# A change to a kernel

A Trainium2 kernel in raw Bass. Each change is traced through the code before it is run; then its result is given, and at the end why.

## The inputs

From the reference program:

~~~python
D_MODEL = 1024
BATCH = 1
SEQ = 512
DEPTH = 1
CTX_LEN = 256
GRID_W = 64
N_HEADS = 16
N_KV_HEADS = 4
GROUP = N_HEADS // N_KV_HEADS
HEAD_DIM = D_MODEL // N_HEADS
ATTN_WIDTH = N_HEADS * HEAD_DIM
KV_WIDTH = N_KV_HEADS * HEAD_DIM
WINDOW = 128
Q_BLOCK = 128
ROPE_BASE = 10000.0
CONV_WIDTH = D_MODEL
CONV_SIZE = 3
N_EXPERTS = 16
EXPERT_FF = D_MODEL
CAPACITY_FACTOR = 2
N_MOD = 6
IN_WIDTH = ATTN_WIDTH + 2 * KV_WIDTH + 3 * CONV_WIDTH + 2 * D_MODEL
EPS = 1e-6
NEG_INF = -1e30
GMLP_WIDTH = 768
GMLP_GROUPS = 4
GMLP_GROUP_DIM = GMLP_WIDTH // GMLP_GROUPS
GMLP_CHUNK = 128
HEAD_DIM_2 = 64
HEADS_PER_GROUP = 4
DILATED_GROUPS = ((128, 1), (512, 4), (2048, 16))
N_ATTN_GROUPS = 3
N_ATTN_HEADS = N_ATTN_GROUPS * HEADS_PER_GROUP
ATTN_WIDTH_2 = N_ATTN_HEADS * HEAD_DIM_2
ATTN_OUT_WIDTH = HEADS_PER_GROUP * HEAD_DIM_2
ATTN_BLOCK = 128
ROPE_THETA = 500000.0
ROT_DIM = HEAD_DIM_2 // 4
N_BRANCHES = 2
D_FF = 2816
CONV_WIDTH_2 = 3
_drawn_inputs = setup_inputs
def setup_inputs(seed=0):
    out = dict(first_inputs(seed))
    for name, value in second_inputs(seed + 1).items():
        if name != "x":
            out[name + "_2"] = value
    return out
def setup_inputs(seed=0):
    import zlib
    import numpy as np
    out = dict(_drawn_inputs(seed))
    spreads = {}
    factors = {'ctx': 3.696,
     'norm1_g': 5.212,
     'attn_sink': 8.0,
     'norm2_g': 6.415,
     'mix_norm_g_2': 4.801,
     'gmlp_norm_g_2': 8.0,
     'ffn_norm_g_2': 11.121,
     'conv_b_2': 31.946,
     'final_norm_g_2': 8.07}
    for name, (base, spread) in spreads.items():
        noise = np.random.default_rng([zlib.crc32(name.encode()), seed]).standard_normal(out[name].shape)
        drawn = base * np.exp(spread * noise) if base else spread * noise
        out[name] = jnp.asarray(drawn.astype(out[name].dtype))
    for name, factor in factors.items():
        out[name] = (out[name] * factor).astype(out[name].dtype)
    return out
~~~

## The kernel

This version passes the check below. Parts that the changes do not touch are left out, as marked.

~~~python
from contextlib import ExitStack
import numpy as np
import concourse.bass as bass
from concourse import mybir
P = 128
T = 512
D = 1024
L = 256
NE = 16
CAP = 64
FF = 2816
F32 = mybir.dt.float32
# ... lines 13 to 39 left out
    def tick(self, key, by=1):
# ... lines 41 to 53 left out
    def wait_ge(self, signal, key):
        if self.counting:
            return
        value = signal.value[key]
        if self.met.get(signal.name, 0) < value:
            self.met[signal.name] = value
            self.e.wait_ge(signal.sem, value)
class Slab:
    def __init__(self, key, sources, nk, cols, slot, place, before, after):
        self.key, self.sources, self.nk, self.cols, self.slot = key, sources, nk, cols, slot
        self.raw = place[:, 0:nk * cols].rearrange("p (k n) -> p k n", n=cols)
        self.flat = place[:, 0:nk * cols]
        self.before, self.after, self.turn = before, after, None
# ... lines 67 to 72 left out
def emit(nc, a, out, top):
# ... lines 74 to 81 left out
    S = {}
    for name in (
# ... lines 84 to 88 left out
        "v_lo v_take v_norm v_put v_soft v_turn v_rope v_conv v_mod v_set v_trig v_route v_gather v_expert "
# ... lines 90 to 92 left out
        S[name] = Signal(name, top.enter_context(nc.semaphore(name)))
    ps = top.enter_context(nc.psum_tensor("ps", [P, 8 * 512], F32))
    def bank(b, lo=0, hi=512):
        return ps[:, b * 512 + lo:b * 512 + hi]
# ... lines 97 to 210 left out
    hls = [[b[:, lo:lo + 512].rearrange("p (i m) -> p i m", m=P) for lo in (0, 512)] for b in (hl, Yh, Yl)]
# ... lines 212 to 264 left out
    hfhv, hflv = chunks(hfh[:, :]), chunks(hfl[:, :])
    as_ = at("as_", 2 * 514, F32, sq + 27648)
    av = as_[:, :].rearrange("p (m t) -> p m t", t=514)
    ac = at("ac", 1024, F32, sq + 28680)
    acv = chunks(ac[:, :])
    otok = at("otok", 4096, F32, sq + 8192)
    ov = otok[:, :].rearrange("p (i d) -> p i d", d=D)
    slabs, splits, last_in, in_ring, last_split = {}, [], {}, [], {}
    w_mod, w_in, w_in2 = a["w_mod"][0], a["w_in"][0], a["w_in_2"][0]
    def rows(w, k0, nk, c0, cols):
        return w[k0 * P:(k0 + nk) * P, c0:c0 + cols].rearrange("(k p) n -> p k n", p=P)
    def slab(key, sources, nk, cols, slot=None, place=None, after=(), split=True):
        if slot is None:
            n = len(in_ring) % 4
            in_ring.append(key)
            slot, place = f"ring{n}", ring[n]
        s = slabs[key] = Slab(key, sources, nk, cols, slot, place, last_in.get(slot), after)
        last_in[slot] = s
# ... lines 283 to 289 stand in the diff
    def piece(key, w, k0, nk, c0, cols=256, split=True, slot=None, place=None):
        slab(key, [(0, cols, rows(w, k0, nk, c0, cols))], nk, cols, slot, place, split=split)
    early = [4, 0, 5, 1, 6, 2, 7, 3]
    early_places = [("md0", md[0]), ("md1", md[1]), ("md2", md[2]), ("ring2", ring[2])]
    piece("k", w_in, 0, 8, 1024)
    for j, n in enumerate(early):
        piece(("mod", n), w_mod, 0, 8, 256 * n, 256, False, *early_places[j % 4])
        if j == 1:
            piece("v", w_in, 0, 8, 1280)
    in_ring.append(None)
    fills = [("q", 0, 0)]
    piece(("q", 0, 0), w_in, 0, 8, 0, P)
    n = 8
    for g in range(4):
        piece(("q", g, 1), w_in, 0, 8, 256 * g + P, P)
        fills.append(("q", g, 1))
        for j in (0, 2, 1):
            piece(("mod", n), w_mod, 0, 8, 256 * n, split=False)
            n += 1
            if j == 1 and g < 3:
                piece(("q", g + 1, 0), w_in, 0, 8, 256 * (g + 1), P)
                fills.append(("q", g + 1, 0))
            piece(("conv", g, j), w_in, 0, 8, 1536 + 1024 * j + 256 * g)
            fills.append(("conv", g, j))
# ... lines 314 to 334 left out
        slot, place, after = turns[(len(slabs) - first) % len(turns)]
        pairs = w[0][e][2 * k * P:(2 * k + 2) * P, :].rearrange("(p k) n -> p k n", k=2)
        slab((which, e, k), [(0, 1024, pairs)], 2, 1024, slot, place, after, split=False)
# ... lines 338 to 367 left out
        piece(("wo2", n), a["w_out_2"][0], 0, 8, 256 * n)
    for half in range(2):
        o0 = 1408 * half
        for n in range(6):
            w = 256 if n < 5 else 128
            piece(("up", half, n), wup, 0, 8, o0 + 256 * n, w)
            piece(("val", half, n), wup, 0, 8, FF + o0 + 256 * n, w)
        for n in range(4):
            piece(("dn", half, n, 0), wdn, 11 * half, 6, 256 * n)
            piece(("dn", half, n, 1), wdn, 11 * half + 6, 5, 256 * n)
    def after_split(s):
        return splits[s.turn + 1] if s.turn + 1 < len(splits) else None
    where, final = {}, {}
    def hi_lo(s):
        n = s.nk * s.cols
        return [h[:, 0:n].rearrange("p (k n) -> p k n", n=s.cols) for h in s.halves]
    first_second = slabs[("u2", 0)].turn
    def split_free(s):
# ... lines 386 to 391 stand in the diff
        k = 4 * it + (0, 2, 3, 4)[place]
        return upto(4 * it + (2, 3, 4)[place]) - upto(k)
    def tensor(engine):
        pe = Engine(engine)
        free = {b: [] for b in range(8)}
        turn = {"banks": [1, 2, 3], "n": 0}
        used = {}
        def mm(o, l, r, start, stop):
            return pe.e.matmul(o, l, r, start=start, stop=stop, skip_group_check=True)
        def tr(o, i, idn):
            return pe.e.transpose(o, i, idn)
        def hold(b, frees):
            for signal, key in free[b]:
                pe.wait_ge(S[signal], key)
            free[b] = frees
        def take(key, frees):
            b = where[key] = turn["banks"][turn["n"] % len(turn["banks"])]
            turn["n"] += 1
            hold(b, frees)
            return b
        def need(ready):
            for signal, key in ready:
                pe.wait_ge(S[signal], key)
        def steps(keys, hh, hl, N, frees, moving=None):
            parts = [slabs[k] for k in keys]
            nm, tot = parts[0].cols // P, sum(s.nk for s in parts)
            name, base = keys[-1], 0
            if len(parts) > 1:
                for m in range(nm):
                    take((name, m), frees(m))
            for s in parts:
                wh, wl = hi_lo(s)
                for m in range(nm):
                    if len(parts) == 1:
                        take((name, m), frees(m))
# ... lines 427 to 433 stand in the diff
                        mm(o, wh[:, k, c], hl[:, kk, 0:N], False, False)
                        i = mm(o, wl[:, k, c], hh[:, kk, 0:N], False, kk == tot - 1)
                        if kk == tot - 1:
                            i.then_inc(*S["pe_group"].tick((name, m)))
                            final[s.key] = (name, m)
                        elif k == s.nk - 1 and m == nm - 1:
                            i.then_inc(*S["pe_group"].tick((s.key, "used")))
                            final[s.key] = (s.key, "used")
                        if k % 2 or k == s.nk - 1:
                            yield m, k
                base += s.nk
        def lin(*args, behind=None):
            for m, k in steps(*args):
                if behind:
                    behind(m, k)
        def wide(key, hh, hl, N, frees, moving):
            s = slabs[key]
            wh, wl = hi_lo(s)
# ... lines 452 to 458 stand in the diff
                    mm(o, wh[:, k, c], hh[:, k, 0:N], k == 0, False)
                    mm(o, wh[:, k, c], hl[:, k, 0:N], False, False)
                    i = mm(o, wl[:, k, c], hh[:, k, 0:N], False, k == s.nk - 1)
                    if k == s.nk - 1:
                        i.then_inc(*S["pe_group"].tick((key, m)))
                        final[key] = (key, m)
                yield k
        def lin_n(key, hh, hl, toks, frees, moving=None):
            s = slabs[key]
            wh, wl = hi_lo(s)
# ... lines 469 to 475 stand in the diff
                    mm(o, hl[:, k, cols], wh[:, k, :], False, False)
                    i = mm(o, hh[:, k, cols], wl[:, k, :], False, k == s.nk - 1)
                i.then_inc(*S["pe_group"].tick((key, n)))
            final[key] = (key, len(toks) - 1)
        turn["banks"] = [0, 1, 2, 3, 4, 5]
        def turn_vec(key, src, n, frees, ready):
            b = take(key, frees)
            need(ready)
            tr(bank(b, 0, n), src, ident[0:n, 0:n]).then_inc(*S["pe_turn"].tick(key))
        turn_vec("c", crow[0:16, :], 16, [("a_take", ("c", 1))], [("id_in", "id"), ("c_in", "c")])
        turn_vec("vec", vrow[0:96, :], 96, [("v_turn", "vec")], [("vec_in", "vec")])
        def to_t(name, src, ntile, blocks):
            for c in blocks:
                b = take((name, c), [("v_turn" if c % 2 else "a_turn", (name, c))])
                for i in range(ntile):
                    pe.wait_ge(S[f"{name}{i}_in"], (name, i))
                    t = tr(bank(b, i * P, (i + 1) * P), src[:, i, c * P:(c + 1) * P], ident)
# ... lines 493 to 517 left out
        def keys(c):
            for part in range(2):
                for name, th, tl in (("x", Hh, Hl), ("ctx", HCh, HCl)):
# ... lines 521 to 524 left out
                    for m in range(2):
                        w = slice(m * P, (m + 1) * P)
                        o = bank(4, m * L, m * L + L) if name == "ctx" else bank(m)
                        if part == 0:
                            pe.wait_ge(S["a_hi"], ("k", 1))
                            mm(o, kh[:, c, w], th[:, c, :], c == 0 and (name == "x" or m == 0), False)
                            pe.wait_ge(S["v_lo"], ("k", 1))
                            mm(o, kl[:, c, w], th[:, c, :], False, False)
                        else:
                            i = mm(o, kh[:, c, w], tl[:, c, :], False, c == 7)
                            if c == 7:
                                i.then_inc(*S["pe_group"].tick(("ck" if name == "ctx" else "k", m)))
        def values_of(c):
            for name, th, tl, N in (("x", Hh, Hl, T), ("ctx", HCh, HCl, L)):
# ... lines 539 to 541 left out
                for n in range(N // P):
# ... lines 543 to 546 left out
                    pe.wait_ge(S["v_lo"], ("v", 1))
                    mm(o, th[:, c, w], vl[:, c, :], False, False)
                    i = mm(o, tl[:, c, w], vh[:, c, :], False, c == 7)
                    if c == 7:
                        i.then_inc(*S["pe_group"].tick(("cv" if name == "ctx" else "v", n)))
        to_t("x", xtok, 4, range(8))
        mod_raw(0)
        norms("x", diag[:, 256:768])
        to_t("ctx", ctok, 2, range(4))
        mod_sum(0)
        to_t("ctx", ctok, 2, range(4, 8))
        mod_raw(1)
        turn_vec("vec2", vrow2[0:112, :], 112, [("v_turn", "vec2")], [("vec2_in", "vec2")])
        norms("ctx", diag[:, 0:256])
        mod_sum(1)
        keys(0)
        for c in (1, 3, 5):
            mod_raw(c + 1)
            keys(c)
            mod_sum(c + 1)
            mod_raw(c + 2)
            values_of(c // 2)
# ... lines 569 to 575 stand in the diff
        for _ in steps([("q", 0, 0)], Hh, Hl, T, lambda m: [("v_rope", (("q", 0, 0), "cos"))]):
# ... lines 577 to 583 stand in the diff
                frees = lambda m: [("v_rope", (key, "cos"))]
            else:
                frees = lambda m: [("a_take" if key[2] == 0 else "v_conv", (key, m))]
            return steps([key], Hh, Hl, T, frees)
        def scores(g, n):
            b, jj = n % 4, n // 4
            lo, hi = max(0, b - 1) * P, min(4, b + 2) * P
            W = hi - lo
            for i in range(2):
                idx = 2 * jj + i
                w0, c0 = (4 * 512, 3 * 512 + 256) if i else (3 * 512 - W, 3 * 512)
                S0, S1 = ps[:, w0:w0 + W], ps[:, c0:c0 + 256]
                qa = Q[:, idx, b * P:(b + 1) * P]
                pe.wait_ge(S["a_rope"], ("q", g, jj))
                pe.wait_ge(S["v_rope"], ("q", g, jj))
                if i == 0:
                    hold("scores", [("a_soft", (g, n, 1))])
                mm(S0, qa, Kh[:, g, lo:hi], True, False)
                mm(S0, qa, Kl[:, g, lo:hi], False, False)
# ... lines 603 to 623 left out
        def values(g, n):
            b = n % 4
            lo = max(0, b - 1)
            nch = min(4, b + 2) - lo
# ... lines 628 to 630 left out
            for c in range(nt):
                vv = Vx[:, lo + c, g * 64:(g + 1) * 64] if c < nch else Vc[:, c - nch, g * 64:(g + 1) * 64]
# ... lines 633 to 637 left out
        def mod_sums(n):
            pe.wait_ge(S["v_mod"], (n, 7))
            hold(5, [("v_mod", (n, "out"))])
            for h in range(2):
                o = acc2[:, n % 2 * 256 + h * P:n % 2 * 256 + (h + 1) * P]
                i = mm(bank(5, 256 + h, 257 + h), o, onesrow[:, 0:1], True, True)
            i.then_inc(*S["pe_mod"].tick((n, "sum")))
        free["scores"] = free[2] + free[3] + free[4]
        def beside():
            for key in fills[1:]:
# ... lines 648 to 651 left out
        turn["banks"] = [0, 1]
        scored = turned = None
        for it in range(32):
            g, n = it // 8, it % 8
            scores(g, n)
            for _ in range(paced(it, 0)):
                next(more)
            if turned:
                values(*turned)
            for _ in range(paced(it, 1)):
                next(more)
            turned = scored
            if turned:
                turn_p(*turned)
            if it % 2 == 0 and it >= 2:
                mod_sums(8 + it // 2 - 1)
            scored = (g, n)
            for _ in range(paced(it, 2)):
# ... lines 670 to 679 stand in the diff
            for n in range(4):
                lin([(gate, n)], Hh, Hl, T, lambda m: [("a_take", ((gate, n), m))])
                lin([(proj, n)], yh, yl, T, lambda m: [("v_take", ((proj, n), m))], lambda k: [("v_put", (part, k))])
        pe.wait_ge(S["router_in"], "router")
        pe.wait_ge(S["v_mod"], (23, "out"))
        hold(5, [("v_route", "dlb")])
        for k in range(8):
            i = mm(ps[0:16, 5 * 512:5 * 512 + 1], wrv[:, k, :], sh2[:, k:k + 1], k == 0, k == 7)
        i.then_inc(*S["pe_route"].tick("bias"))
        pe.wait_ge(S["v_route"], "dlb")
        hold(7, [("v_route", "lg"), ("a_norm", ("x1", "root"))])
        mm(bank(7, 64, 80), onesrow[0:16, 0:P], dlb, True, True).then_inc(*S["pe_route"].tick("bias2"))
        pe.wait_ge(S["v_route"], "both")
        hold(6, [("v_route", "bothp"), ("v_route", "lg0")])
        for r in range(2):
            for half in range(2):
                i = mm(ps[64 * half:64 * half + 64, 6 * 512 + 128 + 8 * r:6 * 512 + 136 + 8 * r], ident[:, r:P:2],
                       both[:, half:16:2], True, True)
        i.then_inc(*S["pe_route"].tick("bothp"))
        turn["banks"] = [0, 1, 2, 3]
# ... lines 700 to 749 left out
        def gather(q):
            pe.wait_ge(S["v_gather"], ("G", q))
            for c in range(8):
                b = take(("xe", q, c), [("a_gather", ("xe", q, c, 1))])
                pe.wait_ge(S["v_gather" if q or c > 1 else "g_gather"], ("lo", q, c))
# ... lines 755 to 815 left out
        turn["banks"] = [5, 6]
# ... lines 817 to 864 left out
        turn["banks"], turn["n"] = [5, 6], 0
# ... lines 866 to 869 left out
        turn["banks"], turn["n"] = [2, 3, 4, 7, 1, 5, 6], 0
# ... lines 871 to 883 left out
        turn["banks"], turn["n"] = [0, 1, 2, 3, 4, 5, 6, 7], 0
# ... lines 885 to 904 left out
        turn["banks"] = [0, 1]
# ... lines 906 to 987 left out
        turn["banks"] = [0, 1, 2, 3, 4, 5, 6, 7]
        lin(["bb"], ybhv, yblv, T, lambda m: [("v_take", ("bb", m))], lambda k: [("v_put", ("yb", k, 3))])
        turn["banks"] = [0, 1, 2, 3, 4, 5, 6]
# ... lines 991 to 1013 left out
        for half in range(2):
# ... lines 1015 to 1019 left out
            if half:
                turn["banks"], turn["n"] = [0, 1, 2], 0
# ... lines 1022 to 1036 left out
    def scalar(engine):
# ... lines 1038 to 1049 left out
        def hi(s):
            if s is None or s.key in split:
                return
            split.add(s.key)
            wh = s.halves[0]
            n = s.nk * s.cols
            for h in range(2):
                c = slice(h * n // 2, (h + 1) * n // 2)
                ac_.wait_ge(S[s.slot], s.key)
                if s.turn > 2:
                    ac_.wait_ge(S[split_free(s)[0]], split_free(s)[1])
                act(wh[:, c], s.flat[:, c], ACT.Copy).then_inc(*S["a_hi"].tick((s.key, h)))
        def ahead(key):
            s = slabs[key]
            hi(s)
            if after_split(s) is not slabs["u2", 0]:
                hi(after_split(s))
# ... lines 1067 to 1103 left out
        hi(slabs["k"])
# ... lines 1105 to 1114 left out
        for c in range(8):
# ... lines 1116 to 1119 left out
            if c == 1:
                hi(slabs["v"])
        hi(slabs["q", 0, 0])
# ... lines 1123 to 1129 left out
        ac_.wait_ge(S["pe_group"], ("ck", 1))
        act(cs, bank(4), ACT.Copy).then_inc(*S["a_take"].tick("ck"))
        ac_.wait_ge(S["a_take"], "ck")
        act(ct[:, :], cs, ACT.Copy).then_inc(*S["a_rope"].tick(("ck", "t")))
        twice("ck", 0, cs[:, 0:L], KCh)
        twice("ck", 1, cs[:, L:2 * L], KCh)
# ... lines 1136 to 1143 left out
            if key != ("q", 0, 0):
                ac_.wait_ge(S["v_rope"], ("q", g - (m == 0), 1 - m))
            act(tbr[:, :], u, ACT.Copy, scale=0.125).then_inc(*S["a_rope"].tick((key, "t")))
            for par in range(2):
                if g:
                    ac_.wait_ge(S["pe_score"], (g - 1, 4 * m + 3, 1))
                i = act(Q[0:64, 2 * m + par, :], u[64 * par:64 * par + 64, :], ACT.Copy, scale=0.125)
            i.then_inc(*S["a_rope"].tick(key))
        def fill(key):
            s = slabs[key]
            for m in range(s.cols // P):
                for kk in range(4):
                    if kk == 0 and owed:
                        query_hi(owed.pop())
                    if kk == 3 and key[0] == "q":
                        owed.append(key)
                    if kk == 3 and key[0] == "conv" and key[2] == 0:
                        ac_.wait_ge(S["pe_group"], (key, m))
# ... lines 1162 to 1168 stand in the diff
            W = P * (min(4, n % 4 + 2) - max(0, n % 4 - 1))
            it = 8 * g + n
            for i in range(2):
                h, k = 4 * g + 2 * (n // 4) + i, 8 * (n % 2) + i
                nm, su, es = (small[:, b + k:b + k + 1] for b in (16, 32, 48))
                lo = 3 * 512 + 256 if i else 3 * 512 - W
                ac_.wait_ge(S["v_soft"], (g, n, "nm", i))
                act(es, sink[:, h:h + 1], ACT.Exp, bias=nm)
                if it > 1:
                    ac_.wait_ge(S["pe_turn"], turned_last((it - 2) // 8, (it - 2) % 8))
                else:
                    ac_.wait_ge(S["v_rope"], ("k", 1))
                act(pbuf[n % 2][:, i, 0:W + 256], ps[:, lo:lo + W + 256], ACT.Exp, bias=nm, accum=su).then_inc(
                    *S["a_soft"].tick((g, n, i)))
        def turn_p(g, n):
            b = n % 4
            nt = min(4, b + 2) - max(0, b - 1) + 2
            for c0 in range(0, nt, 2):
                w = (min(nt, c0 + 2) - c0) * 256
                ac_.wait_ge(S["pe_turn"], (g, n, c0))
                if g or n:
                    it = 8 * g + n - 1
                    ac_.wait_ge(S["pe_value"], (it // 8, it % 8))
                else:
                    ac_.wait_ge(S["v_rope"], ("ck", 1))
                act(M[:, 2560 + c0 * 256:2560 + c0 * 256 + w], bank(6 + (c0 // 2) % 2, 0, w), ACT.Copy).then_inc(
                    *S["a_turn"].tick((g, n, c0)))
        def values(g, n):
            ac_.wait_ge(S["pe_value"], (g, n))
            act(oT[:, 2 * g + n // 4, n % 4 * P:(n % 4 + 1) * P], bank(5, 0, P), ACT.Copy).then_inc(
# ... lines 1199 to 1206 stand in the diff
                yield from fill(key)
        more = beside()
        for _ in range(early_units):
            next(more)
        scored = turned = None
        for it in range(32):
            g, n = it // 8, it % 8
            soft(g, n)
            for _ in range(paced(it, 0)):
                next(more)
            if turned:
                values(*turned)
            for _ in range(paced(it, 1)):
                next(more)
            turned = scored
            if turned:
                turn_p(*turned)
            scored = (g, n)
# ... lines 1225 to 1245 left out
        def split_m(c):
            ac_.wait_ge(S["pe_group"], final.get(("ga", 3)))
# ... lines 1248 to 1252 left out
        for c in range(8):
            ac_.wait_ge(S["pe_group"], final.get(("pc", 3)))
# ... lines 1255 to 1285 left out
        def turn_x(c):
            ac_.wait_ge(S["pe_turn"], ("ht", c))
            ac_.wait_ge(S["pe_group"], final.get(("pa", 3)))
# ... lines 1289 to 1309 left out
        def hi_part(q, c):
# ... lines 1311 to 1317 left out
            act(gathered(q, c)[0], htv[:, :, c * P:(c + 1) * P], ACT.Copy).then_inc(*S["a_gather"].tick(("hi", q, c)))
# ... lines 1319 to 1374 left out
        hi(slabs["u2", 0])
# ... lines 1376 to 1380 left out
        hi(slabs["u2", 1])
# ... lines 1382 to 1426 left out
        free_at = [("pe_group", final.get(("b0", 3))), ("v_take", (("b0", 3), 1)), ("m_out", "m")]
# ... lines 1428 to 1445 left out
                ac_.wait_ge(S["pe_score"], (0, 3, 1, 2))
            for i in range(2):
                r = slice(64 * i, 64 * i + 64)
                if m:
                    for half in (slice(0, 64), slice(64, 128)):
                        t = act(k2hv[half, g, i, :], u[r, :], ACT.Copy)
                else:
                    t = act(q2v[0:64, g, i, :], u[r, :], ACT.Copy, scale=0.125)
            t.then_inc(*S["a_rope"].tick((jj, g, m)))
        def fill2(key):
            s = slabs[key]
            for m in range(2):
                for kk in range(4):
                    if kk == 3 and key[0] == "g1":
                        c = 2 * key[1] + m
                        ac_.wait_ge(S["v_take"], (key, m))
                        act(sg1[:, c, :], sg1[:, c, :], ACT.Sigmoid).then_inc(*S["a_take"].tick((key, m)))
                    if kk == 0 and owed:
# ... lines 1464 to 1470 stand in the diff
            for i in range(2):
                n = 6 * (r % 2) + i
                nm, su = small[:, 98 + n:99 + n], small[:, 100 + n:101 + n]
                ac_.wait_ge(S["v_soft"], (jj, r, "nm", i, 2))
                if jj or r > 1:
                    k = 4 * jj + r - 2
                    ac_.wait_ge(S["pe_turn"], (k // 4, k % 4, 4, 2))
                act(ppv[r % 2][:, i, :], ps[:, 1792:2560] if i else ps[:, 1024:1792], ACT.Exp, bias=nm, accum=su).then_inc(
                    *S["a_soft"].tick((jj, r, i, 2)))
        def turn2(jj, r):
            for c0 in (0, 2, 4):
                ac_.wait_ge(S["pe_turn"], (jj, r, c0, 2))
                if jj or r:
                    k = 4 * jj + r - 1
                    ac_.wait_ge(S["pe_value"], (k // 4, k % 4, 2))
                act(pT2[:, c0 * 256:c0 * 256 + 512], bank(6 + (c0 // 2) % 2), ACT.Copy).then_inc(
                    *S["a_turn"].tick((jj, r, c0, 2)))
        def values2(jj, r):
# ... lines 1489 to 1524 left out
        hi(slabs["bb"])
        values2(*turned)
        turn2(*scored)
        hi(slabs["wo2", 0])
# ... lines 1529 to 1532 left out
        def first_half():
            for i in (0, 2):
                ac_.wait_ge(S["pe_turn"], ("out", 0, i))
                ac_.wait_ge(S["pe_group"], final.get(("val", 1, 5)))
# ... lines 1537 to 1544 left out
        for n in range(4):
            ahead(("wo2", n))
            for c in (2 * n, 2 * n + 1):
                put_scaled("x3", c, [("v_take", ("x3", c)), ("pe_group", final.get(("g1", 3)))], ffng)
# ... lines 1549 to 1554 left out
        for half in range(2):
            for n in range(6):
# ... lines 1557 to 1563 left out
                for m in range(2 if n < 5 else 1):
                    ac_.wait_ge(S["v_take"], (("val", half, n), m))
                    ac_.wait_ge(S["pe_group"], final.get(("dn", 0, 3, 1) if half else ("wo2", 3)))
# ... lines 1567 to 1593 left out
    def vector(engine):
# ... lines 1595 to 1607 left out
        def lo_half(s):
            if s is None or split.get(s.key) == 2:
                return
            h = split.get(s.key, 0)
            split[s.key] = h + 1
            wh, wl = s.halves
            n = s.nk * s.cols
            c = slice(h * n // 2, (h + 1) * n // 2)
            v.wait_ge(S["a_hi"], (s.key, h))
            tt(wl[:, c], s.flat[:, c], wh[:, c].bitcast(F32), ALU.subtract).then_inc(*S["v_lo"].tick((s.key, h)))
        def lo(s):
            lo_half(s)
            lo_half(s)
        def ahead(key):
            s = slabs[key]
            lo(s)
            if after_split(s) is not slabs["u2", 0]:
                lo(after_split(s))
# ... lines 1626 to 1683 left out
        lo(slabs["k"])
# ... lines 1685 to 1692 left out
        for c in range(0, 8, 2):
# ... lines 1694 to 1701 left out
            if c < 6:
                mod_row(c + 2)
                if c == 0:
                    lo(slabs["v"])
# ... lines 1706 to 1709 left out
        def rotate(group, key, b, u, before):
# ... lines 1711 to 1714 left out
            v.e.stream_shuffle(u[:, 512:1024], b, half_turn).then_inc(*S["v_rope"].tick((key, "turn")))
            tt(u[:, 0:512], b, cos, ALU.mult).then_inc(*S["v_rope"].tick((key, "cos")))
        def twice_lo(key, m, src, t, dst):
            v.wait_ge(S["a_rope"], ("ck", "t") if key == "ck" else (key, m, "t"))
# ... lines 1719 to 1723 left out
        lo(slabs["q", 0, 0])
        for m in range(2):
            rotate(("k", m), ("k", m), bank(m), kr[m], [("v_put", ("x", 7))])
            S["v_rope"].value["k", m, "cos"] = S["v_rope"].value[("k", m), "cos"]
        for m in range(2):
            twice_lo("ck", m, cs[:, m * L:m * L + L], ct[:, m * L:m * L + L], KCl)
        twice_lo("k", 0, kr[0][:, 0:512], kt[:, 0:T], Kl)
        def query_lo(key):
            _, g, m = key
            v.wait_ge(S["a_rope"], (key, "t"))
            if g:
                v.wait_ge(S["pe_score"], (g - 1, 4 * m + 3, 1))
            for par in range(2):
                r = slice(64 * par, 64 * par + 64)
                i = stt(Q[64:128, 2 * m + par, :], tb2[r, 0:512], 0.125, tbr[r, :].bitcast(F32), ALU.mult, ALU.subtract)
            i.then_inc(*S["v_rope"].tick(key))
        def fill(key):
            s = slabs[key]
# ... lines 1742 to 1747 stand in the diff
                        rotate((key, m), key, b, tb2, last)
                        owed.append(key)
                    if kk == 3 and key[0] == "conv":
                        c = 2 * key[1] + m
                        y = yf[:, c, :]
                        v.wait_ge(S["pe_group"], (key, m))
                        if key[2] == 2:
                            v.wait_ge(S["a_take"], (("conv", key[1], 0), m))
                            v.wait_ge(S["g_set"], "ends")
                            if c:
                                v.wait_ge(S["v_conv"], ("z", c - 1))
                            tt(z[:, 1:513], b, us[:, m, :], ALU.mult).then_inc(*S["v_conv"].tick((key, m)))
                            v.wait_ge(S["v_conv"], (key, m))
                            v.wait_ge(S["x_out"], "x")
                            ts1(y, z[:, 0:512], cw[:, c:c + 1], ALU.mult).then_inc(*S["v_conv"].tick(("z0", c)))
                            v.wait_ge(S["v_conv"], ("z0", c))
                            stt(y, z[:, 1:513], cw[:, 8 + c:9 + c], y, ALU.mult, ALU.add).then_inc(
                                *S["v_conv"].tick(("z1", c)))
                            v.wait_ge(S["v_conv"], ("z1", c))
                            stt(y, z[:, 2:514], cw[:, 16 + c:17 + c], y, ALU.mult, ALU.add).then_inc(
                                *S["v_conv"].tick(("z", c)))
                        if key[2] == 1:
                            v.wait_ge(S["v_conv"], ("z", c))
                            tt(y, y, b, ALU.mult).then_inc(*S["v_conv"].tick((key, m)))
# ... lines 1772 to 1779 stand in the diff
                s = slabs["mod", n]
                o = acc2[:, n % 2 * 256:n % 2 * 256 + 256]
                for k in range(8):
                    v.wait_ge(S[s.slot], s.key)
                    if k == 0:
                        v.wait_ge(S["a_take"], ("c", 0))
                        if n > 9:
                            v.wait_ge(S["pe_mod"], (n - 2, "sum"))
                        else:
                            v.wait_ge(S["v_turn"], "vec2")
                        ts1(o, s.raw[:, 0, :], cTv[:, 0, 0:1], ALU.mult).then_inc(*S["v_mod"].tick((n, 0)))
                    else:
                        v.wait_ge(S["v_mod"], (n, k - 1))
                        stt(o, s.raw[:, k, :], cTv[:, k, 0:1], o, ALU.mult, ALU.add).then_inc(*S["v_mod"].tick((n, k)))
                    if k % 2:
                        yield
        def mod_sums(n):
            v.wait_ge(S["pe_mod"], (n, "sum"))
            tt(modv[:, 2 * n:2 * n + 2, 0], bank(5, 256, 258), bmod[:, 2 * n:2 * n + 2], ALU.add).then_inc(
                *S["v_mod"].tick((n, "out")))
        def soft(g, n):
            W = P * (min(4, n % 4 + 2) - max(0, n % 4 - 1))
            it = 8 * g + n
            for i in range(2):
                k = 8 * (n % 2) + i
                lo = 3 * 512 + 256 if i else 3 * 512 - W
# ... lines 1806 to 1808 left out
                v.e.reduce_max(small[:, k:k + 1], ps[:, lo:lo + W + 256], axis=AX.X).then_inc(
                    *S["v_soft"].tick((g, n, "max", i)))
            for i in range(2):
                h, k = 4 * g + 2 * (n // 4) + i, 8 * (n % 2) + i
                v.wait_ge(S["sink_in"], "sink")
                v.wait_ge(S["v_soft"], (g, n, "max", i))
                ts(small[:, 16 + k:17 + k], small[:, k:k + 1], sink[:, h:h + 1], -1.0, ALU.max, ALU.mult).then_inc(
                    *S["v_soft"].tick((g, n, "nm", i)))
        def normalise(g, n):
            W = P * (min(4, n % 4 + 2) - max(0, n % 4 - 1))
            for i in range(2):
                k = 8 * (n % 2) + i
                su, es = small[:, 32 + k:33 + k], small[:, 48 + k:49 + k]
                v.wait_ge(S["a_soft"], (g, n, i))
                tt(su, su, es, ALU.add).then_inc(*S["v_soft"].tick((g, n, "sum", i)))
                v.wait_ge(S["v_soft"], (g, n, "sum", i))
                v.e.reciprocal(su, su).then_inc(*S["v_soft"].tick((g, n, "inv", i)))
                v.wait_ge(S["v_soft"], (g, n, "inv", i))
                p = pbuf[n % 2][:, i, 0:W + 256]
                ts1(p, p, su, ALU.mult).then_inc(*S["v_soft"].tick((g, n, "p", i)))
# ... lines 1829 to 1834 stand in the diff
            v.wait_ge(S["pe_group"], ("v", 2 * n + 1))
# ... lines 1836 to 1842 stand in the diff
            for key in fills[1:]:
                for _ in fill(key):
                    if n % 2 == 0:
                        next(mods, None)
                    n += 1
                    yield
            for _ in mods:
                pass
        more = beside()
        for _ in range(early_units):
            next(more)
        for it in range(32):
            g, n = it // 8, it % 8
            soft(g, n)
            for _ in range(paced(it, 0)):
                next(more)
            normalise(g, n)
            for _ in range(paced(it, 1)):
                next(more)
            if it % 2 == 0 and it >= 2:
                mod_sums(8 + it // 2 - 1)
            for _ in range(paced(it, 2)):
# ... lines 1865 to 1876 stand in the diff
            for m in range(2):
                c = 2 * n + m
                v.wait_ge(S["pe_group"], (("pc", n), m))
                v.wait_ge(S["a_take"], (("gc", n), m))
                v.wait_ge(S["pe_value"], (3, 7))
                tt(Mv[:, c, :], bank(where.get((("pc", n), m), 0)), sg[:, m, :], ALU.mult).then_inc(
                    *S["v_take"].tick((("pc", n), m)))
        v.wait_ge(S["v_mod"], (23, "out"))
        stt(gA2[:, :], modv[:, 32:40, 0], 1.0, n2g, ALU.add, ALU.mult).then_inc(*S["v_mod"].tick("scale2"))
        for c in range(8):
            left("o", c, oT, yh, yl)
        def trig():
            def chain(i, key):
                i.then_inc(*S["v_trig"].tick(key))
                v.wait_ge(S["v_trig"], key)
            v.wait_ge(S["pos_in"], "pos")
            chain(cp(ang, posi), 0)
            chain(ts1(ang, ang, cst[:, C_FREQ:C_FREQ + 1], ALU.mult), 1)
            yield
            chain(ts1(tn, ang, TWO_PI_INV, ALU.mult), 2)
            yield
            chain(ts1(tn, tn, MAGIC, ALU.add), 3)
            yield
            chain(ts1(tn, tn, MAGIC, ALU.subtract), 4)
            yield
            chain(ts(nh, tn, 1.0 / 2048, MAGIC, ALU.mult, ALU.add), 5)
            yield
            chain(ts(nh, nh, MAGIC, 2048.0, ALU.subtract, ALU.mult), 6)
# ... lines 1905 to 1999 left out
        def lo_part(q, c):
            v.wait_ge(S["a_gather"], ("hi", q, c))
            hi_, lo_ = gathered(q, c)
            tt(lo_, htv[:, :, c * P:(c + 1) * P], hi_, ALU.subtract).then_inc(*S["v_gather"].tick(("lo", q, c)))
# ... lines 2004 to 2087 left out
        lo_half(slabs["u2", 0])
        left_scaled("f", 0, gg)
        for c in range(2, 8):
            next(back)
            left_scaled("f", c - 1, gg)
            if c == 3:
                lo_half(slabs["u2", 0])
        left_scaled("f", 7, gg)
        lo(slabs["u2", 1])
# ... lines 2097 to 2189 left out
        v.wait_ge(S["pe_group"], final.get(("b0", 3)))
        cp(idb2[:, :], ident).then_inc(*S["v_set"].tick("idb2"))
        for n in range(3):
            ahead(("av", n))
        turn8 = list(range(8, 16)) + list(range(8)) + list(range(16, 32))
        def rope_lo(jj, g, m):
            u = tb[:, 512:1024]
            v.wait_ge(S["a_rope"], (jj, g, m, "t"))
            v.wait_ge(S["m_out"], "m")
            if jj:
                v.wait_ge(S["pe_score"], (0, 3, 1, 2))
            for i in range(2):
                r = slice(64 * i, 64 * i + 64)
                if m:
                    for half in (slice(0, 64), slice(64, 128)):
                        t = tt(k2lv[half, g, i, :], u[r, :], tbr2[r, :].bitcast(F32), ALU.subtract)
                else:
                    t = stt(q2v[64:128, g, i, :], u[r, :], 0.125, tbr2[r, :].bitcast(F32), ALU.mult, ALU.subtract)
            t.then_inc(*S["v_rope"].tick((jj, g, m)))
        def fill2(key):
            s = slabs[key]
# ... lines 2211 to 2216 stand in the diff
                        if (jj, g, m) != (0, 0, 0):
                            last = (jj, g, m - 1) if m else (jj, g - 1, 1) if g else (jj - 1, 2, 1)
                            v.wait_ge(S["a_rope"], last)
                            v.wait_ge(S["v_rope"], last)
                        v.wait_ge(S["v_trig"], "cos2")
                        v.e.stream_shuffle(tb[:, 0:512], b, turn8).then_inc(*S["v_rope"].tick((jj, g, m, "turn")))
                        tt(tb[:, 512:1024], b, cos, ALU.mult).then_inc(*S["v_rope"].tick((jj, g, m, "cos")))
                        owed.append((jj, g, m))
                    if kk == 3 and key[0] == "g1":
                        c = 2 * key[1] + m
                        v.wait_ge(S["pe_group"], (key, m))
                        v.wait_ge(S["x_out2"], "x")
# ... lines 2229 to 2236 stand in the diff
                n = 6 * (r % 2) + i
                v.wait_ge(S["pe_score"], (jj, r, 1, 2))
                v.e.reduce_max(small[:, 96 + n:97 + n], ps[:, 1792:2560] if i else ps[:, 1024:1792], axis=AX.X).then_inc(
                    *S["v_soft"].tick((jj, r, "max", i, 2)))
            for i in range(2):
                n = 6 * (r % 2) + i
                v.wait_ge(S["v_soft"], (jj, r, "max", i, 2))
                if jj or r > 1:
                    k = 4 * jj + r - 2
                    v.wait_ge(S["pe_turn"], (k // 4, k % 4, 4, 2))
                ts1(small[:, 98 + n:99 + n], small[:, 96 + n:97 + n], -1.0, ALU.mult).then_inc(
                    *S["v_soft"].tick((jj, r, "nm", i, 2)))
        def normalise2(jj, r):
            for i in range(2):
                n = 6 * (r % 2) + i
                su, p = small[:, 100 + n:101 + n], ppv[r % 2][:, i, :]
                v.wait_ge(S["a_soft"], (jj, r, i, 2))
# ... lines 2254 to 2291 left out
        lo(slabs["bb"])
        values2(*turned)
        lo(slabs["wo2", 0])
# ... lines 2295 to 2315 left out
        lo(slabs["up", 0, 0])
        lo(slabs["val", 0, 0])
# ... lines 2318 to 2321 left out
        def first_half():
            for i in (1, 3):
                v.wait_ge(S["pe_turn"], ("out", 0, i))
                v.wait_ge(S["pe_group"], final.get(("val", 1, 5)))
# ... lines 2326 to 2388 left out
    def gpsimd(engine):
# ... lines 2390 to 2401 left out
        def turned(key, u):
            g_.wait_ge(S["v_rope"], (key, "turn"))
# ... lines 2404 to 2412 left out
        for key in fills:
            if key[0] == "q":
                turned(key, tb2)
        for c in range(2):
            g_.wait_ge(S["a_gather"], ("hi", 0, c))
            hi_, lo_ = gathered(0, c)
            tt(lo_, htv[:, :, c * P:(c + 1) * P], hi_, ALU.subtract).then_inc(*S["g_gather"].tick(("lo", 0, c)))
# ... lines 2420 to 2425 left out
        g_.wait_ge(S["pe_group"], final.get(("b0", 3)))
        g_.e.dma_start(mk2[:, :], a["const_c"]).then_inc(*S["mask2_in"].tick("mask2", 16))
        for jj in range(2):
            for g in range(3):
                for m in range(2):
                    w, u = tb[:, 0:512], tb[:, 512:1024]
                    g_.wait_ge(S["v_rope"], (jj, g, m, "turn"))
# ... lines 2433 to 2441 left out
        g_.wait_ge(S["pe_group"], final.get(("wo2", 3)))
# ... lines 2443 to 2464 left out
    def over(s):
        if s.turn is not None:
            return "v_lo", (s.key, 1)
# ... lines 2468 to 2538 left out
~~~

## The check

Each version is built for the chip and then run in the instruction-level simulator with its race detector on. The run must end, and the outputs must be finite and agree with the reference within bounds. A version can fail by a data race, a semaphore race, a deadlock, NaN or inf, wrong values, a read of memory that it has not written, or a refusal by the build. The simulator fills memory that was never written with NaN and refuses most reads of bytes that still belong to an earlier tile. The race detector takes semaphore waits and drains, with what follows from them, as order. Queue order serves between TensorE's matmuls and transposes, except in the row-tile case below; on another engine it does not order a compute instruction's write after an earlier compute instruction's read, whatever the distance. It also counts as data races, when nothing orders them, two engines on one PSUM bank and 32-partition quadrant, reads included; two matmuls from different row tiles of one tiling mode into one bank and quadrant; and two Pool instructions in which different Q7 cores both read or both write the same 16 partitions, the cores being counted from each operand's start partition. A wait on an engine's compute instruction covers its earlier compute instructions. Most reads of SBUF or PSUM bytes last written under another tensor's name are refused, padding included.

## Change 1, to the kernel above

~~~diff
--- before.py
+++ after.py
@@ -283,7 +283,7 @@
         if split:
             s.turn = len(splits)
             splits.append(s)
-            into = "x" if key == ("q", 0, 0) else s.turn % 2
+            into = "x" if key == ("q", 0, 0) else s.turn if s.turn < 2 else (s.turn + 1) % 2
             s.halves = wsx if into == "x" else (wsq if ("u2", 0) in slabs else wsp)[into]
             s.last = last_split.get(into)
             last_split[into] = s
@@ -386,6 +386,8 @@
         if s.turn in (first_second, first_second + 1):
             return "pe_down", ("d", 15, 3)
         return "pe_group", final.get(s.last.key)
+    def half_of(s, k):
+        return 0 if 2 * (k + 1) <= s.nk else 1
     early_units, units = 4, 4 * 7 + 8 * 12
     def paced(it, place):
         upto = lambda k: (units - early_units) * k // 128
@@ -427,7 +429,7 @@
                     o = bank(where[name, m], 0, N)
                     for k in range(s.nk):
                         c, kk = slice(m * P, (m + 1) * P), base + k
-                        pe.wait_ge(S["v_lo"], (s.key, 1))
+                        pe.wait_ge(S["v_lo"], (s.key, half_of(s, k)))
                         if moving:
                             need(moving(kk))
                         mm(o, wh[:, k, c], hh[:, kk, 0:N], kk == 0, False)
@@ -452,7 +454,7 @@
             for m in range(s.cols // P):
                 take((key, m), frees(m))
             for k in range(s.nk):
-                pe.wait_ge(S["v_lo"], (key, 2 * k // s.nk))
+                pe.wait_ge(S["v_lo"], (key, half_of(s, k)))
                 need(moving(k))
                 for m in range(s.cols // P):
                     c, o = slice(m * P, (m + 1) * P), bank(where[key, m], 0, N)
@@ -469,7 +471,7 @@
             for n, cols in enumerate(toks):
                 o = bank(take((key, n), frees(n)), 0, s.cols)
                 for k in range(s.nk):
-                    pe.wait_ge(S["v_lo"], (key, 1))
+                    pe.wait_ge(S["v_lo"], (key, half_of(s, k)))
                     if moving:
                         need(moving(k))
                     mm(o, hh[:, k, cols], wh[:, k, :], k == 0, False)
@@ -569,7 +571,7 @@
             mod_sum(c + 2)
             keys(c + 1)
         keys(7)
-        final["k"] = ("k", 1)
+        final["k"] = ("ck", 1)
         free[0], free[1] = [("v_rope", ("k", 0, "cos"))], [("v_rope", ("k", 1, "cos"))]
         free[4] = [("a_take", "ck")]
         turn["banks"] = [6, 7]
@@ -577,7 +579,7 @@
             pass
         for c in range(3, 8):
             values_of(c)
-        final["v"] = ("v", 3)
+        final["v"] = ("cv", 1)
         free[2], free[3], free[5] = [("v_take", ("v", 0))], [("v_take", ("v", 1))], [("v_take", "cv")]
         def fill(key):
             if key[0] == "q":
@@ -670,10 +672,10 @@
                 next(more)
         for _ in more:
             pass
-        mod_sums(23)
         values(*turned)
         turn_p(*scored)
         values(*scored)
+        mod_sums(23)
         free[2] = free[3] = free[4] = free["scores"]
         turn["banks"] = [0, 1, 2, 3, 4, 5, 6]
         for gate, proj, part in (("gc", "pc", "y"), ("ga", "pa", "o")):
@@ -1162,7 +1164,7 @@
                         if key[1]:
                             ac_.wait_ge(S["v_conv"], (("conv", key[1] - 1, 2), m))
                         act(us[:, m, :], bank(where.get((key, m), 0)), ACT.Copy).then_inc(*S["a_take"].tick((key, m)))
-                    if m == 0 and kk == 1 and key != fills[0]:
+                    if m == 0 and kk == 0 and key != fills[0]:
                         hi(after_split(s))
                     yield
         def soft(g, n):
@@ -1199,8 +1201,8 @@
                 *S["a_value"].tick((g, n)))
         for _ in fill(fills[0]):
             pass
+        hi(slabs["q", 0, 1])
         query_hi(owed.pop())
-        hi(slabs["q", 0, 1])
         hi(slabs["conv", 0, 0])
         def beside():
             for key in fills[1:]:
@@ -1464,7 +1466,7 @@
                         rope_hi(*owed.pop())
                     if kk == 3 and key[0] == "qk":
                         owed.append((key[1], key[2], m))
-                    if m == 0 and kk == 1:
+                    if m == 0 and kk == 0:
                         hi(after_split(s))
                     yield
         def soft2(jj, r):
@@ -1742,6 +1744,8 @@
             for m in range(s.cols // P):
                 b = bank(where.get((key, m), 0))
                 for kk in range(4):
+                    if m == 0 and kk in (1, 2) and key != fills[0]:
+                        lo_half(after_split(s))
                     if kk == 3 and key[0] == "q":
                         i = queries.index(key)
                         last = [("a_rope", queries[i - 1]), ("v_rope", queries[i - 1])] if i else [("v_put", ("ctx", 7, "n"))]
@@ -1772,8 +1776,6 @@
                             S["v_conv"].value["y", c] = S["v_conv"].total
                     if kk == 1 and owed:
                         query_lo(owed.pop())
-                    if m == 0 and kk in (2, 3) and key != fills[0]:
-                        lo_half(after_split(s))
                     yield
         def mod_beside():
             for n in range(8, 24):
@@ -1829,6 +1831,7 @@
         queries = [k for k in fills if k[0] == "q"]
         for _ in fill(fills[0]):
             pass
+        lo(slabs["q", 0, 1])
         twice_lo("k", 1, kr[1][:, 0:512], kt[:, T:2 * T], Kl)
         query_lo(owed.pop())
         for n in range(2):
@@ -1836,7 +1839,6 @@
             cp(Vx[:, 2 * n:2 * n + 2, :], bank(2 + n)).then_inc(*S["v_take"].tick(("v", n)))
         v.wait_ge(S["pe_group"], ("cv", 1))
         cp(Vc[:, :, :], bank(5)).then_inc(*S["v_take"].tick("cv"))
-        lo(slabs["q", 0, 1])
         lo(slabs["conv", 0, 0])
         def beside():
             mods, n = mod_beside(), 0
@@ -1865,12 +1867,12 @@
                 next(more)
         for _ in more:
             pass
-        mod_sums(23)
         def left(name, c, o, h, low):
             v.wait_ge(S["a_put"], (name, c))
             tt(low[:, c, :], o[:, c, :], h[:, c, :].bitcast(F32), ALU.subtract).then_inc(*S["v_put"].tick((name, c)))
         for c in range(8):
             left("y", c, yf, yh, yl)
+        mod_sums(23)
         for n in range(4):
             ahead(("gc", n))
             ahead(("pc", n))
@@ -2211,6 +2213,8 @@
             for m in range(2):
                 b = bank(where.get((key, m), 0))
                 for kk in range(4):
+                    if m == 0 and kk in (1, 2):
+                        lo_half(after_split(s))
                     if kk == 3 and key[0] == "qk":
                         _, jj, g = key
                         v.wait_ge(S["pe_group"], (key, m))
@@ -2229,8 +2233,6 @@
                         tt(sg1[:, c, :], b, row, ALU.mult).then_inc(*S["v_take"].tick((key, m)))
                     if kk == 1 and owed:
                         rope_lo(*owed.pop())
-                    if m == 0 and kk in (2, 3):
-                        lo_half(after_split(s))
                     yield
         def soft2(jj, r):
             for i in range(2):
~~~

### Trace

1. Hunks in order.
 - `into`: split halves chosen by `(s.turn + 1) % 2` from turn 2 on (buffers `wsp`, `wsq`, map `last_split`).
 - `half_of`: new helper.
 - `steps`, `wide`, `lin_n`: the `v_lo` wait goes by half.
 - `final["k"]` becomes `("ck", 1)`; `final["v"]` becomes `("cv", 1)`.
 - TensorE: `mod_sums(23)` moves behind the last `values` (bank 5).
 - ScalarE `fill` and `fill2`: `hi(after_split(s))` from kk 1 to kk 0; `hi` of `("q", 0, 1)` before `query_hi`.
 - VectorE `fill` and `fill2`: `lo_half` from kk 2, 3 at the end of the unit to kk 1, 2 at its start; `lo` of `("q", 0, 1)` earlier; `mod_sums(23)` behind `left("y", ...)`.

2. Slots. Turns: k 0, v 1, q00 2 ("x"), q01 3, conv00 4, next slab 5. The old rule gave q01 slot 1 and conv00 slot 0. The new one gives k 0, v 1, q01 (3+1)%2 = 0, conv00 1, turn 5 slot 0. `last_split` then makes q01's last k, conv00's last v, and turn 5's last q01. From turn 5 on, the slab two turns back is the last, so alternation holds.

3. Does q01 overwrite k while TensorE reads it? `hi` waits, for `s.turn > 2`, on `split_free(s)`, that is `"pe_group", final.get(s.last.key)`, now `("ck", 1)`. In `keys(7)` the part-1 loop runs x and then ctx, with m 0 and 1, so the last matmul that reads `kh` ticks ("ck", 1). The part-0 reads of `kl` come earlier. The Trainium skill's TensorE page says matmuls start and complete in program order, so that increment covers every read of both halves. VectorE writes `wl` only after `a_hi`, which followed this wait. Closed; the old ("k", 1) would have left ck reads uncovered.

4. conv00 over v: `values_of(7)` runs x with n 0..3, then ctx with n 0, 1, and the last group ticks ("cv", 1) at c == 7. Both keys exist in `pe_group`, ticked as `("cv", n)` and `("ck", m)`. This closes too.

5. `half_of` against the data. `lo_half` writes flat columns h·n/2 to (h+1)·n/2 with n = nk·cols. For nk 8, k 0..3 end at or before the middle, giving 0; k 4..7 give 1. For nk 6, k 0..2 give 0. For nk 5, chunk 2 straddles: 2·3 = 6 > 5 gives 1, while k 1 gives 4 ≤ 5, so 0. Is `wh` covered? `lo_half` waits `a_hi` (key, h) first, so `v_lo` of a half implies both tensors of that half. Each slab's last k waits for half 1, so `final` still implies every `lo` read of `wh` and `flat`.

6. Can a group opened on half 0 wait for ever on half 1? TensorE then stands inside slab t until VectorE's second `lo_half` for t. VectorE issues it in the fill of slab t−1 at kk 2, before the kk 3 unit that consumes t−1; ScalarE issued both halves of `hi` at kk 0. None needs slab t from TensorE. For the other slabs `ahead` calls `lo`, both halves together. No cycle is printed.

7. Earlier `hi`. In the fill of slab t at kk 0, ScalarE prepares t+1 and waits on the final of t−1. TensorE's units for t−1 come before unit 0 of t, and `paced` places units alike on the engines. For the last unit of t−1, TensorE needs the bank freed by t−2's consumers, which VectorE (ScalarE for a `("conv", g, 0)` slab) reaches in its kk 3 units earlier. At iteration starts `scores` waits for the previous iteration's `a_soft`, already issued by ScalarE. In the same unit `query_hi(owed.pop())` stands before `hi`, as before. VectorE at kk 1 waits for `a_hi` half 0 ahead of `query_lo`; ScalarE's kk 0 unit is not waiting for that `query_lo`, since its `v_rope` wait concerns the preceding query. No deadlock here.

8. `fill2`: `rope_hi` is popped ahead of `hi` on ScalarE, and `rope_lo` stands after `lo_half` on VectorE. The last `qk` owed at m 1 is popped in the next slab's kk 0 and kk 1; its slab is finished by then. The order closes the same way.

9. Start-up. VectorE's `lo` of q01 now precedes `twice_lo("k", 1, ...)` and the `v_take` copies. It needs `hi(q01)`, which needs ("ck", 1) and the q01 load in ring 0, whose former owner is k. TensorE's values 3..7 need `v_lo` of v and no `v_take`. conv00 waits for ("cv", 1), also free of `v_take`. The lines of ScalarE before `fill(fills[0])` are partly left out; no printed one there waits for `twice_lo` of k 1.

10. `mod_sums(23)`. Bank 5 is shared with `values`. Formerly the sum stood before the last two `values`; now `hold(5, [("v_mod", (n, "out"))])` follows them. Inside the loop each even iteration from 2 on already has `mod_sums` after `values`, so `free[5]` carries the `a_value` wait by that order (the `values` hold itself is left out). `start=True` clears bits after the accumulations closed. VectorE's read waits for `pe_mod`; a later user of bank 5 holds on ("v_mod", (23, "out")). No collision shows.

11. Could the delayed VectorE sum stall TensorE? gc may take bank 5 and then waits for `left("y", 0..7)`, which needs ScalarE's `a_put`. ScalarE's y code is left out; its inputs are `yf`, complete before gc, so nothing printed makes it need gc. Two later readers of `modv` wait: `stt(gA2 ...)` and the router on ("v_mod", (23, "out")). `acc2` is read later by TensorE than before; no printed writer follows mod 23.

12. `wsq`. With 3 + 7 q + 12 conv + 16 gate/projection + 4 `wo` slabs, ("u2", 0) is likely turn 42, so it moves from `wsq[0]` to `wsq[1]`. Is that memory free? Both first slabs wait for `"pe_down", ("d", 15, 3)`, alike for the two turns. The addresses are left out, so an overlap with a buffer that frees only between `hi(u2, 0)` and `hi(u2, 1)` cannot be excluded, nor is it shown. The next slabs' `last` follows alternation.

13. Weighing. No certain fault was met. The riskiest new access is q01's split over k's halves, closed by `final["k"] = ("ck", 1)` in `split_free`; the residue is the swapped `wsq` place, where a data race would be the likeliest failure. The forecast is a pass.

Verdict before the run: it passes the check (chance of passing: 77 in 100).

### Result

The version passed the check.

## Why change 1 passed

A near version failed with a data race:

~~~text
RaceCondition: Single-core race (core 0)
WRITE(wsp1h_78) without proper synchronization with prior op READ(wsp1h_78) which is PE instruction #397, but this WRITE is only synchronized with PE instructions through #391.
Prior Instruction I-6711 :  PE Matmult out=[dt.float32@ps_set+2816:[[4096, 128], [1, 256]]] in=[dt.float32r@wsp1h_78_set+1792:[[2048, 128], [1, 256]], dt.float32r@HCl_88_set+1920:[[2048, 128], [1, 128]]] start_tensor_calc=False stop_tensor_calc=True tile_size=(128, 128) tile_position=(0, 0)  update:S[pe_group]++1
[cut]
~~~

From that version to this one:

~~~diff
--- before.py
+++ after.py
@@ -572,5 +572,5 @@
             keys(c + 1)
         keys(7)
-        final["k"] = ("k", 1)
+        final["k"] = ("ck", 1)
         free[0], free[1] = [("v_rope", ("k", 0, "cos"))], [("v_rope", ("k", 1, "cos"))]
         free[4] = [("a_take", "ck")]
@@ -580,5 +580,5 @@
         for c in range(3, 8):
             values_of(c)
-        final["v"] = ("v", 3)
+        final["v"] = ("cv", 1)
         free[2], free[3], free[5] = [("v_take", ("v", 0))], [("v_take", ("v", 1))], [("v_take", "cv")]
         def fill(key):
@@ -1873,4 +1873,5 @@
         for c in range(8):
             left("y", c, yf, yh, yl)
+        mod_sums(23)
         for n in range(4):
             ahead(("gc", n))
@@ -1883,6 +1884,4 @@
                 tt(Mv[:, c, :], bank(where.get((("pc", n), m), 0)), sg[:, m, :], ALU.mult).then_inc(
                     *S["v_take"].tick((("pc", n), m)))
-            if n == 0:
-                mod_sums(23)
         v.wait_ge(S["v_mod"], (23, "out"))
         stt(gA2[:, :], modv[:, 32:40, 0], 1.0, n2g, ALU.add, ALU.mult).then_inc(*S["v_mod"].tick("scale2"))
~~~

The tightest place is the new owner of v's split half. Under `(s.turn + 1) % 2`, `("conv", 0, 0)`, turn 4, follows v there. ScalarE's `hi` then waits on `final.get(s.last.key)`, now `("cv", 1)`. `values_of(7)` reads `vh` for x with n 0 to 3, then ctx with n 0 and 1, so that tick covers the last read.

The near version kept `("v", 3)`. Its message names a read of `wsp1h` at 1792 = 7·256, with HCl at 1920 = 7·256 + 128 and output at 2816 = 5·512 + 256. That is chunk 7, group ("cv", 1), in bank 5. The two ctx groups add six matmuls after ("v", 3): 391 + 6 = 397. The message cuts off the writer, likely ScalarE's `hi` of conv.

In the kernel before the change, `("q", 0, 1)` took this place with the same `("v", 3)`. It is only `P` columns wide, so its split fills 8·128 = 1024 elements, v's chunks 0 to 3, all read before ("v", 3). Conv fills 8·256 = 2048.

The rule comes from the message and the check: a wait covers an engine's instructions only up to the one that ticks.

On a chip. No chip run of this version is shown, and a pass in the simulator leaves that open.

The trace in hindsight. The forecast was right. Step 4 decided the printed race, though step 13 ranks k's half as the riskiest access.

Step 3 is false in "the old ("k", 1) would have left ck reads uncovered". Before `hi(slabs["q", 0, 1])`, ScalarE already runs `ac_.wait_ge(S["pe_group"], ("ck", 1))`, and q01 fills only 1024 elements, chunks 0 to 3, while the two ck matmuls after ("k", 1) read chunk 7.

Step 6 is false in "For the other slabs `ahead` calls `lo`, both halves together": `ahead` passes over `("u2", 0)`, whose two `lo_half` calls stand apart, with `left_scaled` and `next(back)` between them.

Steps 9, 10, 11 and 12 rested partly on left-out lines; the turn in step 12 is a guess. The pass settles, for the simulator, the doubts about the swapped `wsq` place and the moved `mod_sums(23)`.

To carry over. When a change reassigns which slab overwrites a buffer half, check that the recorded last-reader key names the final matmul that reads it, and compare the widths of old and new owner: a narrower owner can hide a key that is too early.
